# Attention phase: program-order scheduling of the tensor engine in place of manual edges and priorities, with a split softmax epilogue, moved accumulator adds and retimed recurrence lanes

A Trainium2 kernel in Tile, reviewed for correctness before it was run.

## The reference

~~~python
import math
import jax, jax.numpy as jnp
from jax import lax
import numpy as np
D_MODEL = 1024
BATCH = 1
SEQ = 1024
DEPTH = 2
CTX_LEN = 256
GRID_W = 64
D_MIX = D_MODEL
EPS = 1e-6
A_HEADS = 4
A_DK = 128
A_DV = 128
A_QK_WIDTH = A_HEADS * A_DK
A_WIDTH = A_HEADS * A_DV
A_CONV = 5
A_CHUNK = 64
B_HEADS = 4
B_NOPE = 64
B_ROPE = 32
B_V = 64
B_Q_LORA = 192
B_KV_LORA = 128
B_WIDTH = B_HEADS * B_V
B_QBLOCK = 128
ROPE_THETA = 10000.0
C_WIDTH = D_MIX - A_WIDTH - B_WIDTH
C_CONV = 3
IN_SIZES = (A_QK_WIDTH, A_QK_WIDTH, A_WIDTH, A_WIDTH, 2 * A_HEADS, 2 * A_HEADS,
            B_Q_LORA, B_KV_LORA + B_ROPE, B_WIDTH,
            C_WIDTH, C_WIDTH, C_WIDTH, C_WIDTH)
N_IN = sum(IN_SIZES)
kernel_name = "hybrid_parallel_heads_dit_block"
F32 = jnp.float32
def rmsnorm(x, g):
    xf = x.astype(F32)
    y = xf * lax.rsqrt(jnp.mean(xf * xf, axis=-1, keepdims=True) + EPS)
    return (y * g.astype(F32)).astype(x.dtype)
def l2norm(x):
    return x * lax.rsqrt(jnp.sum(x * x, axis=-1, keepdims=True) + EPS)
def dwconv_centred(x, w):
    pad = w.shape[0] // 2
    return lax.conv_general_dilated(
        x, w[:, None, :].astype(x.dtype), window_strides=(1,), padding=[(pad, pad)],
        dimension_numbers=("NWC", "WIO", "NWC"), feature_group_count=x.shape[-1])
def split_in(u):
    idx = [int(i) for i in np.cumsum(IN_SIZES)[:-1]]
    return jnp.split(u, idx, axis=-1)
def gdn_prepare(q, k, v, b_raw, a_raw, conv_w, a_log, dt_bias):
    bn, t, _ = q.shape
    qkv = jax.nn.silu(dwconv_centred(jnp.concatenate([q, k, v], axis=-1), conv_w)).astype(F32)
    q, k, v = jnp.split(qkv, [A_QK_WIDTH, 2 * A_QK_WIDTH], axis=-1)
    q = l2norm(q.reshape(bn, t, A_HEADS, A_DK)) * (A_DK ** -0.5)
    k = l2norm(k.reshape(bn, t, A_HEADS, A_DK))
    v = v.reshape(bn, t, A_HEADS, A_DV)
    beta = jax.nn.sigmoid(b_raw.astype(F32).reshape(bn, t, 2, A_HEADS))
    g = -jnp.exp(a_log.astype(F32)) * jax.nn.softplus(
        a_raw.astype(F32).reshape(bn, t, 2, A_HEADS) + dt_bias.astype(F32))
    return q, k, v, g, beta
def gated_delta_chunked(q, k, v, g, beta, s0):
    bn, t, h, _ = q.shape
    n = t // A_CHUNK
    def to_chunks(a):
        a = jnp.moveaxis(a, 2, 1)
        return a.reshape(bn, h, n, A_CHUNK, *a.shape[3:])
    q, k, v, g, beta = (to_chunks(a) for a in (q, k, v, g, beta))
    gc = jnp.cumsum(g, axis=-1)
    causal = jnp.tril(jnp.ones((A_CHUNK, A_CHUNK), bool))
    strict = jnp.tril(jnp.ones((A_CHUNK, A_CHUNK), F32), -1)
    diff = gc[..., :, None] - gc[..., None, :]
    decay = jnp.where(causal, jnp.exp(jnp.where(causal, diff, 0.0)), 0.0)
    kb = k * beta[..., None]
    lower = jnp.einsum("bhnik,bhnjk->bhnij", kb, k) * decay * strict
    a_mat = jnp.eye(A_CHUNK, dtype=F32) + lower
    u = lax.linalg.triangular_solve(a_mat, v * beta[..., None], left_side=True, lower=True, unit_diagonal=True)
    w = lax.linalg.triangular_solve(a_mat, kb * jnp.exp(gc)[..., None], left_side=True, lower=True,
                                    unit_diagonal=True)
    qk = jnp.einsum("bhnik,bhnjk->bhnij", q, k) * decay
    q_dec = q * jnp.exp(gc)[..., None]
    k_dec = k * jnp.exp(gc[..., -1:] - gc)[..., None]
    g_tot = jnp.exp(gc[..., -1])
    def step(s, xs):
        w_n, u_n, qk_n, qd_n, kd_n, gt_n = xs
        v_new = u_n - jnp.einsum("bhck,bhkv->bhcv", w_n, s)
        o_n = jnp.einsum("bhck,bhkv->bhcv", qd_n, s) + jnp.einsum("bhij,bhjv->bhiv", qk_n, v_new)
        s = s * gt_n[..., None, None] + jnp.einsum("bhck,bhcv->bhkv", kd_n, v_new)
        return s, o_n
    xs = tuple(jnp.moveaxis(a, 2, 0) for a in (w, u, qk, q_dec, k_dec, g_tot))
    s_fin, o = lax.scan(step, s0, xs)
    o = jnp.transpose(o, (1, 0, 3, 2, 4)).reshape(bn, t, h, A_DV)
    return o, s_fin
def gdn_bidir(q, k, v, g, beta, s0_f, s0_b):
    o_f, s_f = gated_delta_chunked(q, k, v, g[:, :, 0], beta[:, :, 0], s0_f)
    rev = lambda a: jnp.flip(a, axis=1)
    o_b, s_b = gated_delta_chunked(rev(q), rev(k), rev(v), rev(g[:, :, 1]), rev(beta[:, :, 1]), s0_b)
    return o_f + rev(o_b), s_f, s_b
def gdn_output(o, z, norm_g):
    bn, t = z.shape[:2]
    o = rmsnorm(o, norm_g).reshape(bn, t, A_WIDTH).astype(z.dtype)
    return o * jax.nn.silu(z)
def axial_rope_tables(rows):
    r = jnp.repeat(jnp.arange(rows), GRID_W)
    col = jnp.tile(jnp.arange(GRID_W), rows)
    n_freq = B_ROPE // 4
    inv_freq = ROPE_THETA ** (-jnp.arange(n_freq, dtype=F32) / n_freq)
    ang = jnp.concatenate([r[:, None] * inv_freq, col[:, None] * inv_freq], axis=-1)
    return jnp.cos(ang)[:, None, :], jnp.sin(ang)[:, None, :]
def rope_2d(x, cos, sin):
    x2 = x.astype(F32).reshape(*x.shape[:-1], B_ROPE // 2, 2)
    x0, x1 = x2[..., 0], x2[..., 1]
    out = jnp.stack([x0 * cos - x1 * sin, x0 * sin + x1 * cos], axis=-1)
    return out.reshape(x.shape).astype(x.dtype)
def mla_queries(q_a, norm_g, w_qb, cos, sin):
    bn, t, _ = q_a.shape
    q = (rmsnorm(q_a, norm_g) @ w_qb).reshape(bn, t, B_HEADS, B_NOPE + B_ROPE)
    if cos is not None:
        q = jnp.concatenate([q[..., :B_NOPE], rope_2d(q[..., B_NOPE:], cos, sin)], axis=-1)
    return q
def mla_keys_values(kv_a, norm_g, w_kvb, cos, sin):
    bn, t, _ = kv_a.shape
    c_kv, k_pe = kv_a[..., :B_KV_LORA], kv_a[..., B_KV_LORA:]
    kv = (rmsnorm(c_kv, norm_g) @ w_kvb).reshape(bn, t, B_HEADS, B_NOPE + B_V)
    k_nope, v = kv[..., :B_NOPE], kv[..., B_NOPE:]
    k_pe = k_pe[:, :, None, :]
    if cos is not None:
        k_pe = rope_2d(k_pe, cos, sin)
    k = jnp.concatenate([k_nope, jnp.broadcast_to(k_pe, (bn, t, B_HEADS, B_ROPE))], axis=-1)
    return k, v
def softmax_attention(q, k, v):
    bn, t, h, dq = q.shape
    nb = t // B_QBLOCK
    scale = dq ** -0.5
    qb = jnp.moveaxis(q.reshape(bn, nb, B_QBLOCK, h, dq), 1, 0)
    def block(q_blk):
        s = jnp.einsum("bqhd,bkhd->bhqk", q_blk, k).astype(F32) * scale
        p = jax.nn.softmax(s, axis=-1).astype(v.dtype)
        return jnp.einsum("bhqk,bkhd->bqhd", p, v)
    o = lax.map(block, qb)
    return jnp.moveaxis(o, 0, 1).reshape(bn, t, h * v.shape[-1])
def conv_branch(h, b_gate, c_gate, z, conv_w):
    return b_gate * dwconv_centred(c_gate * h, conv_w) * jax.nn.silu(z)
def modulate(x, g, shift, scale):
    return rmsnorm(x, g) * (1.0 + scale) + shift
def hybrid_layer(x, ctx, mod_x, mod_c, norm_g, w_in, gdn_conv, gdn_a_log, gdn_dt_bias, gdn_norm_g,
                 mla_q_norm_g, mla_w_qb, mla_kv_norm_g, mla_w_kvb, conv_w, w_out, cos, sin, update_ctx):
    bn = x.shape[0]
    shift_x, scale_x, gate_x = jnp.split(mod_x, 3, axis=-1)
    shift_c, scale_c, gate_c = jnp.split(mod_c, 3, axis=-1)
    hx = modulate(x, norm_g, shift_x, scale_x)
    hc = modulate(ctx, norm_g, shift_c, scale_c)
    (xq, xk, xv, xz_a, xb, xa, xq_a, xkv_a, xz_b, xh, xbg, xcg, xz_c) = split_in(hx @ w_in)
    (cq, ck, cv, cz_a, cb, ca, cq_a, ckv_a, cz_b, ch, cbg, ccg, cz_c) = split_in(hc @ w_in)
    zeros = jnp.zeros((bn, A_HEADS, A_DK, A_DV), F32)
    o_ac, s_f, s_b = gdn_bidir(*gdn_prepare(cq, ck, cv, cb, ca, gdn_conv, gdn_a_log, gdn_dt_bias), zeros, zeros)
    o_ax, _, _ = gdn_bidir(*gdn_prepare(xq, xk, xv, xb, xa, gdn_conv, gdn_a_log, gdn_dt_bias), s_f, s_b)
    a_x = gdn_output(o_ax, xz_a, gdn_norm_g)
    k_c, v_c = mla_keys_values(ckv_a, mla_kv_norm_g, mla_w_kvb, None, None)
    k_x, v_x = mla_keys_values(xkv_a, mla_kv_norm_g, mla_w_kvb, cos, sin)
    q_x = mla_queries(xq_a, mla_q_norm_g, mla_w_qb, cos, sin)
    b_x = softmax_attention(q_x, jnp.concatenate([k_x, k_c], axis=1),
                            jnp.concatenate([v_x, v_c], axis=1)) * jax.nn.silu(xz_b)
    c_x = conv_branch(xh, xbg, xcg, xz_c, conv_w)
    x = x + gate_x * (jnp.concatenate([a_x, b_x, c_x], axis=-1) @ w_out)
    if update_ctx:
        a_c = gdn_output(o_ac, cz_a, gdn_norm_g)
        q_c = mla_queries(cq_a, mla_q_norm_g, mla_w_qb, None, None)
        b_c = softmax_attention(q_c, k_c, v_c) * jax.nn.silu(cz_b)
        c_c = conv_branch(ch, cbg, ccg, cz_c, conv_w)
        ctx = ctx + gate_c * (jnp.concatenate([a_c, b_c, c_c], axis=-1) @ w_out)
    return x, ctx
def setup_inputs(seed: int = 0) -> dict:
    key = jax.random.key(seed)
    ks = jax.random.split(key, 20)
    nrm = lambda k, shape, s: jax.random.normal(k, shape, F32) * s
    x = nrm(ks[0], (BATCH, SEQ, D_MODEL), 1.0)
    c = nrm(ks[1], (BATCH, D_MODEL), 1.0)
    ctx = nrm(ks[2], (BATCH, CTX_LEN, D_MODEL), 1.0)
    c_ctx = nrm(ks[3], (D_MODEL,), 1.0)
    w_ada = nrm(ks[4], (DEPTH, D_MODEL, 3 * D_MODEL), 0.5 * D_MODEL ** -0.5)
    b_ada = nrm(ks[5], (DEPTH, 3 * D_MODEL), 0.02)
    norm_g = 1.0 + nrm(ks[6], (DEPTH, D_MODEL), 0.1)
    w_in = nrm(ks[7], (DEPTH, D_MODEL, N_IN), D_MODEL ** -0.5)
    gdn_conv = nrm(ks[8], (DEPTH, A_CONV, 2 * A_QK_WIDTH + A_WIDTH), A_CONV ** -0.5)
    gdn_a_log = jnp.log(jax.random.uniform(ks[9], (DEPTH, 2, A_HEADS), F32, 1.0, 16.0))
    dt = jnp.exp(jax.random.uniform(ks[10], (DEPTH, 2, A_HEADS), F32, math.log(1e-3), math.log(1e-1)))
    gdn_dt_bias = dt + jnp.log(-jnp.expm1(-dt))
    gdn_norm_g = 1.0 + nrm(ks[11], (DEPTH, A_DV), 0.1)
    mla_q_norm_g = 1.0 + nrm(ks[12], (DEPTH, B_Q_LORA), 0.1)
    mla_w_qb = nrm(ks[13], (DEPTH, B_Q_LORA, B_HEADS * (B_NOPE + B_ROPE)), B_Q_LORA ** -0.5)
    mla_kv_norm_g = 1.0 + nrm(ks[14], (DEPTH, B_KV_LORA), 0.1)
    mla_w_kvb = nrm(ks[15], (DEPTH, B_KV_LORA, B_HEADS * (B_NOPE + B_V)), B_KV_LORA ** -0.5)
    conv_w = nrm(ks[16], (DEPTH, C_CONV, C_WIDTH), C_CONV ** -0.5)
    w_out = nrm(ks[17], (DEPTH, D_MIX, D_MODEL), D_MIX ** -0.5)
    final_norm_g = 1.0 + nrm(ks[18], (D_MODEL,), 0.1)
    return {"x": x, "c": c, "ctx": ctx, "c_ctx": c_ctx, "w_ada": w_ada, "b_ada": b_ada,
            "norm_g": norm_g, "w_in": w_in, "gdn_conv": gdn_conv, "gdn_a_log": gdn_a_log,
            "gdn_dt_bias": gdn_dt_bias, "gdn_norm_g": gdn_norm_g, "mla_q_norm_g": mla_q_norm_g,
            "mla_w_qb": mla_w_qb, "mla_kv_norm_g": mla_kv_norm_g, "mla_w_kvb": mla_w_kvb,
            "conv_w": conv_w, "w_out": w_out, "final_norm_g": final_norm_g}
def reference(x, c, ctx, c_ctx, w_ada, b_ada, norm_g, w_in, gdn_conv, gdn_a_log, gdn_dt_bias, gdn_norm_g,
              mla_q_norm_g, mla_w_qb, mla_kv_norm_g, mla_w_kvb, conv_w, w_out, final_norm_g):
    ROWS = x.shape[1] // GRID_W
    cos, sin = axial_rope_tables(ROWS)
    for l in range(DEPTH):
        mod_x = (jax.nn.silu(c) @ w_ada[l] + b_ada[l])[:, None, :]
        mod_c = jax.nn.silu(c_ctx) @ w_ada[l] + b_ada[l]
        x, ctx = hybrid_layer(x, ctx, mod_x, mod_c, norm_g[l], w_in[l], gdn_conv[l], gdn_a_log[l],
                              gdn_dt_bias[l], gdn_norm_g[l], mla_q_norm_g[l], mla_w_qb[l],
                              mla_kv_norm_g[l], mla_w_kvb[l], conv_w[l], w_out[l], cos, sin,
                              l < DEPTH - 1)
    return rmsnorm(x, final_norm_g)
_drawn_inputs = setup_inputs
def setup_inputs(seed=0):
    import zlib
    import numpy as np
    out = dict(_drawn_inputs(seed))
    spreads = {}
    factors = {'ctx': 4.294,
     'c_ctx': 5.896,
     'gdn_norm_g': 2.864,
     'mla_q_norm_g': 8.0,
     'mla_w_qb': 4.418,
     'mla_kv_norm_g': 8.0}
    for name, (base, spread) in spreads.items():
        noise = np.random.default_rng([zlib.crc32(name.encode()), seed]).standard_normal(out[name].shape)
        drawn = base * np.exp(spread * noise) if base else spread * noise
        out[name] = __import__('jax').numpy.asarray(drawn.astype(out[name].dtype))
    for name, factor in factors.items():
        out[name] = (out[name] * factor).astype(out[name].dtype)
    return out
~~~

## The kernel before

This version passed the check below.

Parts that the change does not touch are left out, as marked.

~~~python
from contextlib import ExitStack
import concourse.bass as bass
import concourse.tile as tile
from concourse import mybir
from concourse._compat import with_exitstack
F32 = mybir.dt.float32
F32R = mybir.dt.float32r
ACTF = mybir.ActivationFunctionType
ALU = mybir.AluOpType
AX = mybir.AxisListType
D = 1024
KD = 8
NT = 10
NX = 8
TOK = 1280
EPS = 1e-6
O_Q, O_K, O_V, O_ZA, O_AB, O_ZB, O_H, O_BG, O_CG, O_ZC = 0, 512, 1024, 1536, 2048, 2416, 2672, 2928, 3184, 3440
N_AB = 368
C_ID, C_SUM, C_UP, C_LO, C_ONE, C_COS, C_SIN, C_END = 0, 128, 160, 288, 416, 544, 672, 800
GROUPS = ((0, 512), (512, 512), (1024, 256))
SEGS = ((0, 2, 1024), (1024, 1030, 256))
PADW = 1288
# ... lines 23 to 43 left out
):
    nc = tc.nc
    DEPTH = w_ada.shape[0]
    sb = ctx.enter_context(tc.tile_pool(name="sb", bufs=1))
    ps = ctx.enter_context(tc.tile_pool(name="ps", bufs=1, space=bass.MemoryType.PSUM))
    dr = ctx.enter_context(tc.tile_pool(name="dr", bufs=1, space=bass.MemoryType.DRAM))
    BUFS = {"B16": 7, "B4": 2, "W8": 2, "T5": 5, "P4": 4, "P2": 7, "sm": 4, "h5": 2, "br": 1, "st": 8}
    def st(shape, tag, dtype=F32, name=None):
        return sb.tile(shape, dtype, tag=tag, name=name or tag, bufs=BUFS[tag])
    def const(shape, name, dtype=F32):
        return sb.tile(shape, dtype, tag=name, name=name, bufs=1)
    def bank():
        return ps.tile([128, 512], F32, tag="b", name="bank", bufs=8)
    def dram(shape, name):
        return dr.tile(shape, F32, tag=name, name=name, bufs=1)
    V, A, P, T, S = nc.vector, nc.scalar, nc.gpsimd, nc.tensor, nc.sync
    def bc(ap, n):
        return ap.unsqueeze(2).to_broadcast([ap.shape[0], ap.shape[1], n])
    def split(raw, hi, lo, eng=V):
        A.activation(out=hi, in_=raw, func=ACTF.Copy)
        eng.tensor_tensor(out=lo, in0=raw, in1=hi.bitcast(F32), op=ALU.subtract)
    def copy_a(out, in_):
        A.activation(out=out, in_=in_, func=ACTF.Copy)
    def mm3(outp, pairs):
        n = len(pairs)
        for q, (lh, rh) in enumerate(pairs):
            ins = T.matmul(outp, lhsT=lh, rhs=rh, start=q == 0, stop=q == n - 1)
        return ins
    def queue_behind(ins, before):
        tc.add_manual_dep(ins.ins, before.ins.name, mybir.DependencyInfo(mybir.DependencyClass.NoSync, mybir.DependencyReason.DATA), reason="order")
    class Sched:
        def __init__(self):
            self.now = 0.0
            self.lanes = []
        def add(self, *gens):
            for g in gens:
                self.lanes.append([self.now, g])
        def pool(self, gens, width):
            it = iter(gens)
            def worker():
                for g in it:
                    yield from g
            self.add(*[worker() for _ in range(width)])
        def tick(self, dt):
            self.now += dt
            for lane in list(self.lanes):
                if lane[0] <= self.now:
                    d = next(lane[1], self)
                    if d is self:
                        self.lanes.remove(lane)
                    else:
                        lane[0] = self.now + (3.0 if d is None else d)
        def until(self, cond):
            n = 0
            while not cond():
                self.tick(1.0)
                n += 1
                assert n < 3000
    sch = Sched()
    class Flags(dict):
        def put(self, key, delay=0.0):
            self[key] = sch.now + delay
        def ok(self, *keys):
            return all(k in self and self[k] <= sch.now for k in keys)
    ccol = st([128, 2, KD], "sm", name="ccol")
    S.dma_start(out=ccol, in_=cvec)
# ... lines 110 to 144 left out
    LY = [dict(A2=const([128, 2, KD], f"A2{l}"), B2=const([128, 2, KD], f"B2{l}"), col=const([128, 102], f"col{l}"),
# ... lines 146 to 149 left out
    class Ada:
# ... lines 151 to 156 left out
        def mm(self, k4, wa, pm):
            for r in range(4):
                T.matmul(pm[32 * r:32 * r + 32, 0:256], lhsT=csl[:, 4 * k4 + r, :], rhs=wa[:, r, :],
                         start=k4 == 0, stop=k4 == 1, tile_position=(0, 32 * r))
        def bias(self, q):
            c0 = 2048 + 256 * q
# ... lines 163 to 185 left out
        def lane(self):
            todo = [(t, q, k4) for t in self.thirds for q in range(4) for k4 in range(2)]
            def get(n):
                wa = st([128, 4, 256], "P4", name="wa")
                self.load(*todo[n], wa)
                return wa
            for n, (t, q, k4) in enumerate(todo):
                if k4 == 0:
                    brow = self.bias(q) if t == 2 else None
# ... lines 195 to 205 left out
    def alloc_h(g):
        n = GROUPS[g][1]
        if g < 2:
            return tuple(st([128, KD, n], "B16", F32R, name=f"h_{w}") for w in ("hi", "lo"))
        hc = st([128, 2, KD, n], "B16", F32R, name="h_c")
        return hc[:, 0], hc[:, 1]
# ... lines 212 to 217 left out
    def x_norm(xt, dst=None, tag="P4"):
# ... lines 219 to 222 left out
        P.tensor_tensor(s2, s2, nhalf[:, 0:1], ALU.pow)
        dst = jk if dst is None else dst
        V.tensor_scalar(dst, xt, s2, None, ALU.mult)
        return dst
    def h_tile(l, i, xn, h):
# ... lines 228 to 230 left out
        for q in range(2):
# ... lines 232 to 235 left out
            for k in range(4):
                kk = 4 * q + k
                A.activation(out=hm[:, k], in_=pt[:, k * 128:(k + 1) * 128], func=ACTF.Identity,
                             scale=y["A2"][:, t, kk:kk + 1], bias=y["B2"][:, t, kk:kk + 1])
            hi, lo = (w[:, 4 * q:4 * q + 4, off:off + 128] for w in h)
            V.tensor_copy(out=hi, in_=hm)
            V.tensor_tensor(out=lo, in0=hm, in1=hi.bitcast(F32), op=ALU.subtract)
            yield 1.0
    A.activation(out=csl[:, :, 0:2].rearrange("p k t -> p t k"), in_=ccol, func=ACTF.Silu)
# ... lines 245 to 266 left out
    for l in range(DEPTH):
        last = l == DEPTH - 1
        n_act = NX if last else NT
        col = LY[l]["col"]
        wm, wmf = [], Flags()
        def load_mla(ahead=2):
            wm.extend(st([128, KD, N_AB], "B16", F32R, name=f"wm_{w}") for w in ("hi", "lo"))
            def get(k2):
                wr = st([128, 2, N_AB], "P4", name="wr")
# ... lines 276 to 278 left out
            for k2 in range(4):
                yield 2.0
                kk = slice(2 * k2, 2 * k2 + 2)
                split(raws.pop(0), wm[0][:, kk], wm[1][:, kk])
                if k2 + ahead < 4:
                    raws.append(get(k2 + ahead))
# ... lines 285 to 296 left out
        def mla_tile(i):
            off = i * 128 - GROUPS[grp(i)][0]
            h_hi, h_lo = hg[grp(i)]
            pm = bank()
            mm3(pm[:, 0:N_AB], [(lh[:, k, off:off + 128], rh[:, k, :]) for lh, rh in ((h_hi, wm[0]), (h_lo, wm[0]), (h_hi, wm[1]))
                                for k in range(KD)])
            V.tensor_copy(out=ab[:, i, :], in_=pm[:, 0:16])
# ... lines 304 to 306 left out
            s1 = st([128, 2], "st", name="s1")
            for q, (a0, a1) in enumerate(((0, 192), (192, 320))):
                A.activation(out=jk[:, 0:a1 - a0], in_=ml[:, a0:a1], func=ACTF.Square, scale=float(a1 - a0) ** -0.5, accum_out=s1[:, q:q + 1])
            P.tensor_scalar(s1, s1, 1.0, EPS, ALU.mult, ALU.add)
            P.tensor_tensor(s1, s1, nhalf[:, 0:2], ALU.pow)
            for q, (a0, a1) in enumerate(((0, 192), (192, 320))):
                V.tensor_scalar(ml[:, a0:a1], ml[:, a0:a1], s1[:, q:q + 1], None, ALU.mult)
            if i < NX:
                rope(ml[:, 320:352].unsqueeze(1), i, 1)
# ... lines 316 to 366 left out
        def parts(n_tok):
            return [(g, t0, n, 2 + t0 if g < 2 else 1030) for g, (t0, n) in enumerate(GROUPS) if t0 < n_tok]
        class Block:
            def __init__(self, c0, n_tok, post0, post1=None):
# ... lines 371 to 376 left out
            def mm(self, g):
                t0, n = GROUPS[g]
                pb = bank()
                for q, (wi, hi) in enumerate(((0, 0), (0, 1), (1, 0))):
                    for k in range(KD):
                        T.matmul(pb[:, 0:n], lhsT=self.w[:, wi, k, :], rhs=hg[g][hi][:, k, :], start=q + k == 0, stop=q == 2 and k == KD - 1)
                    sch.tick(0.0034 * n)
                self.ps[g] = pb
        def borders(pad):
            for a0, a1 in ((0, 2), (1026, 1030), (1286, 1288)):
                P.memset(pad[:, a0:a1], 0.0)
        def conv(pad, taps, hi):
            acc = st([128, PADW], "T5", name="acc")
            r = len(taps) // 2
            A.activation(out=acc[:, 2:hi], in_=pad[:, 2:hi], func=ACTF.Copy, scale=col[:, taps[r]:taps[r] + 1])
            for t, ci in enumerate(taps):
                if t != r:
# ... lines 394 to 396 left out
        KQ = {}
# ... lines 398 to 518 left out
        def prep(i):
# ... lines 520 to 524 left out
            E = st([128, 4, 128], "P2", name="E")
# ... lines 526 to 531 left out
            M = st([128, 4, 128], "P2", name="M")
# ... lines 533 to 542 left out
        def prep_q(i):
            E = st([128, 4, 128], "P2", name="Eq")
# ... lines 545 to 559 left out
        def base_inverse(bt, tiles):
# ... lines 561 to 571 left out
            L = st([128, 32, 32], "T5", name="L")
# ... lines 573 to 575 left out
            N = Mb
# ... lines 577 to 591 left out
        def merge(i, bt, tl):
            while not based.ok(bt):
                yield 1.0
            M = st([128, 4, 128], "P2", name="Mm")
# ... lines 596 to 599 left out
            Z = tt[:, 1024:1152].rearrange("p (h c) -> p h c", h=4)
            N = st([128, 2, 4, 128], "P4", name="N")
# ... lines 602 to 663 left out
        def run_blocks(blocks, hooks):
            n = len(blocks)
            for q in range(n):
                if q in hooks:
                    hooks[q]()
                b = blocks[q]
                for n_g, (g, _, w, _) in enumerate(parts(b.n_tok)):
                    b.mm(g)
                    if n_g == 0 and q > 1 and blocks[q - 2].post1:
                        blocks[q - 2].post1(blocks[q - 2])
                if q + 2 < n:
# ... lines 675 to 707 left out
        def kv_lane(i):
            while len(merged) < NT:
                yield 1.0
            if "c" not in qkv:
                qkv["c"] = [st([128, TOK], "T5", F32R, name=f"ckv{w}") for w in range(2)]
                qkv["pe"] = st([128, TOK], "T5", name="pes")
# ... lines 714 to 726 left out
        act = [i for i in (8, 9, 0, 1, 2, 3, 4, 5, 6, 7) if i < n_act]
        qgs = [g for g in (2, 0, 1) if g < 2 or not last]
        QA, Q = {}, {}
        def q_rows(g):
# ... lines 731 to 752 left out
        def q_head(g, h):
# ... lines 754 to 756 left out
            pq = bank()[:, 0:n]
            mm3(pq, [(wq[:, 0, h], qa[:, 0, 0:n]), (wq[:, 0, h], qa[:, 1, 0:n]), (wq[:, 1, h], qa[:, 0, 0:n]),
                     (wq[:, 2, h], qb[:, 0:n]), (wq[:, 3, h], qb[:, 0:n])])
            qt = st([128, 2, 512], "P4", F32R, name="qt")
            hi, lo = qt[:, 0, 0:n], qt[:, 1, 0:n]
            w = 96 if rot is None else 64
            copy_a(hi[0:w], pq[0:w])
            V.tensor_tensor(out=lo[0:w], in0=pq[0:w], in1=hi[0:w].bitcast(F32), op=ALU.subtract)
            if rot is not None:
                r1 = st([128, 512], "P2", name="r1")
                r2 = st([128, 512], "P2", name="r2")
# ... lines 768 to 770 left out
                copy_a(hi[64:96], r1[64:96])
                P.tensor_tensor(lo[64:96], r1[64:96], hi[64:96].bitcast(F32), ALU.subtract)
            Q[g, h] = dict(qt=qt)
        z2 = [z_block(O_ZA, j, za_d) for j in range(2)]
        bl = [conv_block(nm, h) for nm in ("k", "q") for h in range(4)]
        bl += [c_block(j, q) for j in range(2) for q in range(4)]
        bl += [conv_block("v", h) for h in range(4)]
        bl += [z_block(O_ZA, j, za_d) for j in range(2, 4)] + [z_block(O_ZB, j, zb_d) for j in range(2)]
        todo = [8, 9] * last + [i for i in range(NT) if i < NX or not last]
        def mla_next():
            i = todo.pop(0)
            mla_tile(i)
            sch.tick(3.7)
        def fill(cond):
            while not cond():
                if todo and wmf.ok(0) and hdone.ok(todo[0]):
                    mla_next()
                else:
                    sch.tick(1.0)
                    assert sch.now < 1e4, (l, todo, hdone, wmf)
        free = Flags()
        def adas():
            yield from Ada(l, (2,)).lane()
            if not last:
                yield from Ada(l + 1, (0, 1)).lane()
            free.put("ada")
        if l == 0:
            def x_lane(i):
# ... lines 799 to 801 left out
                yield 2.0
                if grp(i) not in hg:
                    hg[grp(i)] = alloc_h(grp(i))
                yield from h_tile(0, i, xt, hg[grp(i)])
                hdone.put(i, 1.0)
            ml = load_mla(4)
            x4.append(load_x(0, 1))
            next(ml)
            x4 += [load_x(0, i) for i in range(2, 4)]
            S.dma_start(out=cst[:, C_UP:C_END], in_=cst_in[:, C_UP:C_END])
            ends = []
            for t in (0, 1):
                for hf in range(2):
                    pms = [bank(), bank()]
                    for k4 in range(2):
# ... lines 817 to 819 left out
                        if k4 == 0:
                            for e in ends:
                                next(e, None)
                    ends = [ad.close(t, 2 * hf + j, pms[j]) for j in range(2)]
                    for e in ends:
                        next(e)
                    if t == 1 and hf == 0:
                        x_norm(x4[0], x4[0], "T5")
            for e in ends:
                next(e, None)
            next(ml)
            next(ml)
            hg[0] = alloc_h(0)
            for i in range(4):
                for j in ((1, 2), (3,), (), ())[i]:
                    x_norm(x4[j], x4[j], "T5")
                for _ in h_tile(0, i, x4[i], hg[0]):
                    next(ml, None)
                hdone.put(i)
                if i == 1:
# ... lines 840 to 859 left out
        bl[1].load()
        if not last:
            for b in z2:
                b.mm(1)
                b.post_g(b, 1)
            fill(lambda: hdone.ok(8, 9))
        for q, b in enumerate(z2):
            g = parts(n_tok_a)[-1][0]
            b.mm(g)
            bl[q].split()
            b.post_g(b, g)
        bl[2].load()
        if not last:
            vectors(l + 1)
        fill(lambda: not todo)
        def start_prep_q():
            def lane():
# ... lines 877 to 887 left out
        def start_merge():
            todo_m = list(merges)
            def worker(first):
                while todo_m:
                    if first or (len(based) == 3 and free.ok("ada", "q")):
                        yield from todo_m.pop(0)
                    else:
# ... lines 895 to 898 left out
        sch.add(gates_())
        if last:
            sch.add(adas())
        run_blocks(bl, {4: start_prep, 5: start_base, 9: start_prep_q, 8: start_merge, 21: start_kv})
# ... lines 903 to 907 left out
        vt = st([128, 8, 512], "B16", name="vt")
        vx = vt[:, 0:5].rearrange("p a (b f) -> p (a b) f", b=2)
        def v_tile(i):
            cs = slice(i * 128, (i + 1) * 128)
            pv = bank()
            wv = wk[:, :, 256:512]
            mm3(pv[:, 0:256], ((ckv[0][:, cs], wv[:, 0]), (ckv[1][:, cs], wv[:, 0]), (ckv[0][:, cs], wv[:, 1])))
            copy_a(vx[:, i], pv[:, 0:256])
        def k_pair(h0):
            ws = wk[:, :, 64 * h0:64 * h0 + 128]
            for g in (2, 0, 1):
                t0, n = GROUPS[g]
                cs = slice(t0, t0 + n)
                pk = bank()
                mm3(pk[:, 0:n], ((ws[:, 0], ckv[0][:, cs]), (ws[:, 0], ckv[1][:, cs]), (ws[:, 1], ckv[0][:, cs])))
                for r in range(2):
                    h = h0 + r
                    hi, lo = (kh[:, h, cs], kl[:, h, cs]) if g < 2 else (kc[:, 0, h, :], kc[:, 1, h, :])
                    pr = pk[64 * r:64 * r + 64, 0:n]
                    copy_a(hi[0:64], pr)
                    V.tensor_tensor(out=lo[0:64], in0=pr, in1=hi[0:64].bitcast(F32), op=ALU.subtract)
                    copy_a(hi[64:97], pes[64:97, cs])
                    (V if h < 2 else P).tensor_tensor(out=lo[64:96], in0=pes[64:96, cs], in1=hi[64:96].bitcast(F32), op=ALU.subtract)
        def a_keys(g):
            return [8, 9] if g == 2 else list(range(NT))
        def key_tile(h, kt):
            if kt < NX:
                return kh[:, h, kt * 128:(kt + 1) * 128], kl[:, h, kt * 128:(kt + 1) * 128]
            return kc[:, 0, h, (kt - NX) * 128:(kt - NX + 1) * 128], kc[:, 1, h, (kt - NX) * 128:(kt - NX + 1) * 128]
        def a_max(u):
            g = u["g"]
            m = GROUPS[g][1] // 128
            nm = u["nm"] = st([128, 8], "st", name="nm")
            for j in range(m):
                for r in range(2):
                    h = 2 * u["pair"] + r
                    mx = st([128, 4], "st", name="mx")
                    for gk, (t0, n) in enumerate(GROUPS):
                        if g == 2 and gk < 2:
                            continue
                        pb = bank()
                        T.matmul(pb[:, 0:n], lhsT=Q[g, h]["qt"][0:96, 0, j * 128:(j + 1) * 128],
                                 rhs=kh[0:96, h, t0:t0 + n] if gk < 2 else kc[0:96, 0, h, :], start=True, stop=True)
                        V.tensor_reduce(mx[:, gk:gk + 1], pb[:, 0:n], AX.X, ALU.max)
                        if gk < 2:
                            yield
                    V.tensor_reduce(nm[:, r * m + j:r * m + j + 1], mx[:, 2 if g == 2 else 0:3], AX.X, ALU.max, negate=True)
                    yield
        def a_shift(u):
            m = GROUPS[u["g"]][1] // 128
            pn = bank()
            T.transpose(pn[0:2 * m, 0:128], u["nm"][:, 0:2 * m], ident)
            rw = st([8, 128], "h5", F32R, name="rw")
            copy_a(rw[0:2 * m], pn[0:2 * m, 0:128])
            for r, gh in enumerate(heads(u)):
                S.dma_start(out=Q[gh]["qt"][96:97, 0, 0:128 * m].bitcast(F32).rearrange("p (j t) -> p j t", j=m), in_=rw[r * m:(r + 1) * m].bitcast(F32))
        def a_scores(u, kts, filler):
            g, pair = u["g"], u["pair"]
            n = GROUPS[g][1]
            pts = [st([128, 2, 512], "T5", name="probT") for _ in range(2)]
            for kk, kt in enumerate(kts):
                for r in range(2):
                    h = 2 * pair + r
                    qt = Q[g, h]["qt"]
                    hi, lo = key_tile(h, kt)
                    pb = bank()[:, 0:n]
                    u["last"] = mm3(pb, [(hi[0:97], qt[0:97, 0, 0:n]), (hi[0:96], qt[0:96, 1, 0:n]), (lo[0:96], qt[0:96, 0, 0:n])])
                    A.activation(out=pts[r][:, kk, 0:n], in_=pb, func=ACTF.Exp)
                    sch.tick(0.0014 * n)
                    filler()
            return pts
        def a_pv(u, kts, pts, after=None):
            g, pair = u["g"], u["pair"]
            n = GROUPS[g][1]
            keys = a_keys(g)
            if "po" not in u:
                u["po"] = bank()
            with tc.high_priority(offset=400):
                for kk, kt in enumerate(kts):
                    for r in range(2):
                        hh = 2 * pair + r
                        ins = T.matmul(u["po"][64 * r:64 * r + 64, 0:n], lhsT=vx[:, kt, hh * 64:hh * 64 + 64], rhs=pts[r][:, kk, 0:n],
                                 start=kt == keys[0], stop=kt == keys[-1], tile_position=(0, 64 * r))
                        if after is not None:
                            queue_behind(ins, after)
            for r in range(2):
                acc = vt[:, 5 + r, 0:n]
                ab_ = [pts[r][:, kk, 0:n] for kk in range(2)]
                if kts[0] == keys[0]:
                    ins = [(ab_[0], ab_[1])]
                else:
                    ins = [(acc, ab_[0]), (acc, ab_[1])]
                for a0, a1 in ins:
                    if r:
                        P.tensor_tensor(acc, a0, a1, ALU.add)
                    else:
                        V.tensor_tensor(out=acc, in0=a0, in1=a1, op=ALU.add)
        def a_out(u):
            g, pair = u["g"], u["pair"]
            t0, n = GROUPS[g]
            zb = st([128, 512], "P2", name="zb")[:, 0:n]
            S.dma_start(out=zb, in_=zb_d[pair, :, t0:t0 + n])
            yield 1.5
            sm = bank()[:, 0:n]
            for r in range(2):
                T.matmul(sm[64 * r:64 * r + 64], lhsT=cst[:, C_ONE:C_ONE + 64], rhs=vt[:, 5 + r, 0:n], start=True, stop=True,
                         tile_position=(0, 64 * r))
            rc = vt[:, 7, 0:n]
            V.reciprocal(out=rc, in_=sm)
            V.tensor_tensor(out=rc, in0=u["po"][:, 0:n], in1=rc, op=ALU.mult)
            P.tensor_tensor(zb, zb, rc, ALU.mult)
            S.dma_start(out=bx_d[pair, :, t0:t0 + n], in_=zb)
        order = ([8, 9] + list(range(8)), [9, 8] + list(range(7, -1, -1)))
        ring = [st([128, 8, 4, 128], "B16", name=f"ring{q}") for q in range(2)]
        rpos = {"n": 0}
        def rslot():
            rpos["n"] = (rpos["n"] + 1) % 14
            return ring[rpos["n"] // 8][:, rpos["n"] % 8]
        seen = {}
        recurred = Flags()
        def recur(d):
            Sd = ring[1][:, 6 + d]
            def load(i):
                ld = {}
                for nm, src in (("vr", vr_d[i]), ("n", nn_d[i, :, d]), ("kt", kt_d[i])):
                    ld[nm] = rslot()
                    S.dma_start(out=ld[nm], in_=src)
                if i < n_act:
                    ld["qk"] = rslot()
                    S.dma_start(out=ld["qk"], in_=qk_d[i, :, d])
                    if i != order[d][0]:
                        ld["qd"] = rslot()
                        S.dma_start(out=ld["qd"], in_=row_d[1, i * 8 + g0:i * 8 + g0 + 4, :].partition_broadcast(128))
                return ld
            g0 = 4 * d
            nxt = None
            for s, i in enumerate(order[d]):
                if nxt is None:
                    while not merged.ok(i):
                        yield 1.0
                    nxt = load(i)
                    yield 3.0
                ld = nxt
                nxt = None
                need_o = i < n_act
                qd = ld.get("qd")
                X = ld["vr"]
                if s:
                    p3 = bank().rearrange("p (h f) -> p h f", h=4)
                    for h in range(4):
                        T.matmul(p3[:, h], lhsT=kq("k", h, i), rhs=Sd[:, h], start=True, stop=True)
                    for h in range(4):
                        V.scalar_tensor_tensor(out=X[:, h], in0=p3[:, h], scalar=negeg[:, i, g0 + h:g0 + h + 1], in1=X[:, h],
                                               op0=ALU.mult, op1=ALU.add)
                    if need_o:
                        qsrc = KQ["q"][0][:, :, i * 128:(i + 1) * 128] if i < NX else KQ["q"][1][:, :, (i - NX) * 128:(i - NX + 1) * 128]
                        P.tensor_tensor(qd, qd, qsrc, ALU.mult)
                    yield 2.8
                v3 = bank().rearrange("p (h f) -> p h f", h=4)
                for h in range(4):
                    T.matmul(v3[:, h], lhsT=ld["n"][:, h], rhs=X[:, h], start=True, stop=True)
                vd = st([128, 4, 128], "P2", name="vd")
                V.tensor_tensor(out=vd, in0=v3, in1=bc(bd[:, i, g0:g0 + 4], 128), op=ALU.mult)
                if need_o:
                    vv = ld["vr"]
                    for h in range(4):
                        A.activation(out=vv[:, h], in_=v3[:, h], func=ACTF.Copy, scale=bco[:, i, g0 + h:g0 + h + 1])
                yield 2.6
                d3 = bank().rearrange("p (h f) -> p h f", h=4)
                for h in range(4):
                    T.matmul(d3[:, h], lhsT=ld["kt"][:, h], rhs=vd[:, h], start=True, stop=True)
                if need_o:
                    o3 = bank().rearrange("p (h f) -> p h f", h=4)
                    for h in range(4):
                        if s:
                            T.matmul(o3[:, h], lhsT=qd[:, h], rhs=Sd[:, h], start=True, stop=False)
                        T.matmul(o3[:, h], lhsT=ld["qk"][:, h], rhs=vv[:, h], start=not s, stop=True)
                if s:
                    for h in range(4):
                        V.scalar_tensor_tensor(out=Sd[:, h], in0=Sd[:, h], scalar=gtot[:, i, g0 + h:g0 + h + 1], in1=d3[:, h],
                                               op0=ALU.mult, op1=ALU.add)
                else:
                    V.tensor_copy(out=Sd, in_=d3)
                if need_o:
                    ot = st([128, 4, 128], "P2", name="ot")
                    if i in seen:
                        S.dma_start(out=ot, in_=o_d[i])
                        V.tensor_tensor(out=ot, in0=o3, in1=ot, op=ALU.add)
                    else:
                        copy_a(ot, o3)
                    S.dma_start(out=o_d[i], in_=ot)
                    seen[i] = True
                if s + 1 < NT and merged.ok(order[d][s + 1]):
                    nxt = load(order[d][s + 1])
                yield 2.0
            recurred.put(d)
        sch.add(recur(0), recur(1))
        units = [dict(g=g, pair=p) for g in qgs for p in range(2)]
        def heads(u):
            return [(u["g"], 2 * u["pair"] + r) for r in range(2)]
        def warm(u, vs):
            for g, h in heads(u):
                q_head(g, h)
            sch.tick(2.4)
            mg = a_max(u)
            for i in vs:
                for _ in range(2):
                    next(mg, None)
                v_tile(i)
                sch.tick(0.8)
            for _ in mg:
                sch.tick(0.25)
            a_shift(u)
        k_pair(0)
        sch.tick(1.7)
        sch.until(lambda: qgs[0] in QA)
        warm(units[0], range(8 if last else NT))
        k_pair(2)
        sch.tick(1.7)
        if last:
            for i in (8, 9):
                v_tile(i)
            sch.tick(0.8)
        else:
            warm(units[1], ())
# ... lines 1133 to 1137 left out
        def load_wo():
            while not recurred.ok(0, 1):
                yield 1.0
            for nm, src in (("gate_x", LY[l]["gate"][0]), ("gate_c", final_norm_g if last else LY[l]["gate"][1])):
                gates.append(st([128, D], "B4", name=nm))
                S.dma_start(out=gates[-1], in_=src.partition_broadcast(128))
# ... lines 1144 to 1156 left out
        def finish(i):
# ... lines 1158 to 1186 left out
            for q in range(2):
                pw = bank()
                wh, wl = wo[q]
                mm3(pw, [(mix[:, a_, k], w_[:, k]) for a_, w_ in ((0, wh), (1, wh), (0, wl)) for k in range(KD)])
                cs = slice(512 * q, 512 * q + 512)
                tm = st([128, 512], "P2", name="tm")
                V.tensor_tensor(out=tm, in0=pw, in1=gates[0 if i < NX else 1][:, cs], op=ALU.mult)
                V.tensor_tensor(out=xt[:, cs], in0=xt[:, cs], in1=tm, op=ALU.add)
                if last:
                    if q == 0:
                        sf = st([128, 2], "st", name="sf")
                    A.activation(out=tm, in_=xt[:, cs], func=ACTF.Square, scale=D ** -0.5, accum_out=sf[:, q:q + 1])
            if not last:
                S.dma_start(out=xs_d[i], in_=xt)
                return
            V.scalar_tensor_tensor(out=sf[:, 0:1], in0=sf[:, 0:1], scalar=EPS, in1=sf[:, 1:2], op0=ALU.add, op1=ALU.add)
            P.tensor_tensor(sf[:, 0:1], sf[:, 0:1], nhalf[:, 0:1], ALU.pow)
            for q in range(2):
                cs = slice(512 * q, 512 * q + 512)
                V.scalar_tensor_tensor(out=xt[:, cs], in0=xt[:, cs], scalar=sf[:, 0:1], in1=gates[1][:, cs], op0=ALU.mult, op1=ALU.mult)
                S.dma_start(out=out[0, i * 128:(i + 1) * 128, cs], in_=xt[:, cs])
        done, hdone, zpre = {}, Flags(), []
        fg = [finish(i) for i in act]
        hg.clear()
        def ahead(q):
            for lag in (2, 1, 0):
                if 0 <= q - lag < n_act:
                    next(fg[q - lag], None)
        def h_lane(i, nl):
            xn = x_norm(done[i], done[i] if i in act[6:9] else None)
            yield 2.0
            while grp(i) == 1 and not wof.ok(1):
                yield 1.0
            if grp(i) not in hg:
                hg[grp(i)] = alloc_h(grp(i))
            yield from h_tile(nl, i, xn, hg[grp(i)])
            hdone.put(i, 1.0)
        sch.add(load_wo())
        prev = None
        for x_, u in enumerate(units):
            keys = a_keys(u["g"])
            steps = [keys[q:q + 2] for q in range(0, len(keys), 2)]
            nxt = units[x_ + 1] if (1 if last else 2) <= x_ + 1 < nu else None
            if nxt:
                mg = a_max(nxt)
            def filler():
                if nxt and (len(steps) == 1 or 1 <= q <= 3):
                    for _ in range(6 if len(steps) == 1 else 2):
                        if next(mg, u) is not u:
                            sch.tick(0.25)
            for q, kts in enumerate(steps):
                if nxt and q == 0:
                    sch.until(lambda: nxt["g"] in QA)
                    for gh in heads(nxt):
                        q_head(*gh)
                    sch.tick(2.4)
                    if nxt["pair"] == 1 and nxt["g"] == 0:
                        sch.add(q_rows(1))
                if nxt and q == 4:
                    a_shift(nxt)
                pts = a_scores(u, kts, filler)
                if prev:
                    a_pv(*prev, after=u["last"])
                    if prev[0] is not u:
                        sch.add(a_out(prev[0]))
                        for gh in heads(prev[0]):
                            Q.pop(gh)
                    sch.tick(0.0035 * GROUPS[prev[0]["g"]][1])
                prev = (u, kts, pts)
                if nxt and len(steps) == 1:
                    for _ in mg:
                        pass
                    a_shift(nxt)
                if x_ == nu - 1 and q in (1, 3):
                    sch.until(lambda: len(recurred) == 2)
                    ahead(q // 2)
        a_pv(*prev)
        sch.add(a_out(prev[0]))
        Q.clear()
        ahead(2)
        sch.tick(1.8)
        sch.until(lambda: wof.ok(0))
        for q in range(3, n_act + 3):
            ahead(q)
            next(fg[q - 3], None)
            if q < n_act + 2:
                sch.tick(10.4)
            if last:
                continue
            if q > n_act:
                zpre.append(split_w(zr))
            if n_act <= q < n_act + 2:
                zr = load_w(l + 1, O_ZA + 128 * (q - n_act))
            if q == n_act + 2:
                wof.put(1)
            sch.add(h_lane(act[q - 3], l + 1))
_OUTS = [((1, 1024, 1024), 'float32')]
def _constants():
    import numpy as np
    a = np.zeros((128, C_END), np.float32)
    a[:, C_ID:C_ID + 128] = np.eye(128)
    a[:, C_UP:C_UP + 128] = np.triu(np.ones((128, 128)))
    a[:, C_LO:C_LO + 128] = np.tril(np.ones((128, 128)))
    a[:, C_ONE:C_ONE + 128] = 1.0
    r = np.repeat(np.arange(16), 64).astype(np.float32)
    w = np.tile(np.arange(64), 16).astype(np.float32)
# ... lines 1293 to 1301 left out
def _layout(inputs):
# ... lines 1303 to 1311 left out
    rows[:, 76] = np.tile(inputs["mla_q_norm_g"][:, 128:192], (1, 2))
# ... lines 1313 to 1330 left out
def kernel(**inputs):
    import numpy as _np
    import concourse.bacc as _bacc
    import concourse.tile as _tile
    from concourse import mybir as _mybir
    from concourse.bass_utils import run_bass_kernel_spmd as _run
    nc = _bacc.Bacc("TRN2", target_bir_lowering=False, num_devices=1)
    arrays, args = {}, []
    for name, a in _layout(inputs).items():
        arrays[f"in_{name}_dram"] = a
        args.append(nc.dram_tensor(f"in_{name}_dram", a.shape, _mybir.dt.from_np(a.dtype), kind="ExternalInput").ap())
    for i, (shape, dtype) in enumerate(_OUTS):
        dt = _mybir.dt.from_np(_np.dtype(dtype))
        args.append(nc.dram_tensor(f"out_{i}_dram", shape, dt, kind="ExternalOutput").ap())
    with _tile.TileContext(nc, schedule_with_timeline_sim=True) as tc:
        kernel_body(tc, *args)
    r = _run(nc, [arrays], core_ids=[0])
# ... lines 1348 to 1350 left out
~~~

## The change

The change puts every tensor-engine instruction of the attention and recurrence phase into traced order with `tc.manual_schedule`. This replaces the per-matmul ordering edges and the raised priority on the probability-times-value products. The epilogue `a_out` becomes an explicit two-part generator: its gate load is issued early, and its sum, reciprocal and store run one score step later. Most softmax-denominator adds move to GpSimd, and the recurrence lanes get longer gaps so that their operands are ready when the tensor engine reaches them.

~~~diff
--- before.py
+++ after.py
@@ -66,12 +66,9 @@
         A.activation(out=out, in_=in_, func=ACTF.Copy)
     def mm3(outp, pairs):
         n = len(pairs)
         for q, (lh, rh) in enumerate(pairs):
-            ins = T.matmul(outp, lhsT=lh, rhs=rh, start=q == 0, stop=q == n - 1)
-        return ins
-    def queue_behind(ins, before):
-        tc.add_manual_dep(ins.ins, before.ins.name, mybir.DependencyInfo(mybir.DependencyClass.NoSync, mybir.DependencyReason.DATA), reason="order")
+            T.matmul(outp, lhsT=lh, rhs=rh, start=q == 0, stop=q == n - 1)
     class Sched:
         def __init__(self):
             self.now = 0.0
             self.lanes = []
@@ -970,45 +967,42 @@
                     h = 2 * pair + r
                     qt = Q[g, h]["qt"]
                     hi, lo = key_tile(h, kt)
                     pb = bank()[:, 0:n]
-                    u["last"] = mm3(pb, [(hi[0:97], qt[0:97, 0, 0:n]), (hi[0:96], qt[0:96, 1, 0:n]), (lo[0:96], qt[0:96, 0, 0:n])])
+                    mm3(pb, [(hi[0:97], qt[0:97, 0, 0:n]), (hi[0:96], qt[0:96, 1, 0:n]), (lo[0:96], qt[0:96, 0, 0:n])])
                     A.activation(out=pts[r][:, kk, 0:n], in_=pb, func=ACTF.Exp)
                     sch.tick(0.0014 * n)
                     filler()
             return pts
-        def a_pv(u, kts, pts, after=None):
+        def a_pv(u, kts, pts):
             g, pair = u["g"], u["pair"]
             n = GROUPS[g][1]
             keys = a_keys(g)
             if "po" not in u:
                 u["po"] = bank()
-            with tc.high_priority(offset=400):
-                for kk, kt in enumerate(kts):
-                    for r in range(2):
-                        hh = 2 * pair + r
-                        ins = T.matmul(u["po"][64 * r:64 * r + 64, 0:n], lhsT=vx[:, kt, hh * 64:hh * 64 + 64], rhs=pts[r][:, kk, 0:n],
-                                 start=kt == keys[0], stop=kt == keys[-1], tile_position=(0, 64 * r))
-                        if after is not None:
-                            queue_behind(ins, after)
+            for kk, kt in enumerate(kts):
+                for r in range(2):
+                    hh = 2 * pair + r
+                    T.matmul(u["po"][64 * r:64 * r + 64, 0:n], lhsT=vx[:, kt, hh * 64:hh * 64 + 64], rhs=pts[r][:, kk, 0:n],
+                             start=kt == keys[0], stop=kt == keys[-1], tile_position=(0, 64 * r))
             for r in range(2):
                 acc = vt[:, 5 + r, 0:n]
                 ab_ = [pts[r][:, kk, 0:n] for kk in range(2)]
                 if kts[0] == keys[0]:
                     ins = [(ab_[0], ab_[1])]
                 else:
                     ins = [(acc, ab_[0]), (acc, ab_[1])]
                 for a0, a1 in ins:
-                    if r:
+                    if kts[-1] == keys[-1] and r == 0:
+                        V.tensor_tensor(out=acc, in0=a0, in1=a1, op=ALU.add)
+                    else:
                         P.tensor_tensor(acc, a0, a1, ALU.add)
-                    else:
-                        V.tensor_tensor(out=acc, in0=a0, in1=a1, op=ALU.add)
         def a_out(u):
             g, pair = u["g"], u["pair"]
             t0, n = GROUPS[g]
             zb = st([128, 512], "P2", name="zb")[:, 0:n]
             S.dma_start(out=zb, in_=zb_d[pair, :, t0:t0 + n])
-            yield 1.5
+            yield
             sm = bank()[:, 0:n]
             for r in range(2):
                 T.matmul(sm[64 * r:64 * r + 64], lhsT=cst[:, C_ONE:C_ONE + 64], rhs=vt[:, 5 + r, 0:n], start=True, stop=True,
                          tile_position=(0, 64 * r))
@@ -1016,8 +1010,9 @@
             V.reciprocal(out=rc, in_=sm)
             V.tensor_tensor(out=rc, in0=u["po"][:, 0:n], in1=rc, op=ALU.mult)
             P.tensor_tensor(zb, zb, rc, ALU.mult)
             S.dma_start(out=bx_d[pair, :, t0:t0 + n], in_=zb)
+            yield
         order = ([8, 9] + list(range(8)), [9, 8] + list(range(7, -1, -1)))
         ring = [st([128, 8, 4, 128], "B16", name=f"ring{q}") for q in range(2)]
         rpos = {"n": 0}
         def rslot():
@@ -1061,9 +1056,9 @@
                                                op0=ALU.mult, op1=ALU.add)
                     if need_o:
                         qsrc = KQ["q"][0][:, :, i * 128:(i + 1) * 128] if i < NX else KQ["q"][1][:, :, (i - NX) * 128:(i - NX + 1) * 128]
                         P.tensor_tensor(qd, qd, qsrc, ALU.mult)
-                    yield 2.8
+                    yield 3.4
                 v3 = bank().rearrange("p (h f) -> p h f", h=4)
                 for h in range(4):
                     T.matmul(v3[:, h], lhsT=ld["n"][:, h], rhs=X[:, h], start=True, stop=True)
                 vd = st([128, 4, 128], "P2", name="vd")
@@ -1071,9 +1066,9 @@
                 if need_o:
                     vv = ld["vr"]
                     for h in range(4):
                         A.activation(out=vv[:, h], in_=v3[:, h], func=ACTF.Copy, scale=bco[:, i, g0 + h:g0 + h + 1])
-                yield 2.6
+                yield 3.0
                 d3 = bank().rearrange("p (h f) -> p h f", h=4)
                 for h in range(4):
                     T.matmul(d3[:, h], lhsT=ld["kt"][:, h], rhs=vd[:, h], start=True, stop=True)
                 if need_o:
@@ -1101,8 +1096,10 @@
                     nxt = load(order[d][s + 1])
                 yield 2.0
             recurred.put(d)
         sch.add(recur(0), recur(1))
+        in_order = tc.manual_schedule(engines={mybir.EngineType.PE})
+        in_order.__enter__()
         units = [dict(g=g, pair=p) for g in qgs for p in range(2)]
         def heads(u):
             return [(u["g"], 2 * u["pair"] + r) for r in range(2)]
         def warm(u, vs):
@@ -1221,9 +1218,9 @@
                 hg[grp(i)] = alloc_h(grp(i))
             yield from h_tile(nl, i, xn, hg[grp(i)])
             hdone.put(i, 1.0)
         sch.add(load_wo())
-        prev = None
+        prev = ending = None
         for x_, u in enumerate(units):
             keys = a_keys(u["g"])
             steps = [keys[q:q + 2] for q in range(0, len(keys), 2)]
             nxt = units[x_ + 1] if (1 if last else 2) <= x_ + 1 < nu else None
@@ -1245,11 +1242,15 @@
                 if nxt and q == 4:
                     a_shift(nxt)
                 pts = a_scores(u, kts, filler)
                 if prev:
-                    a_pv(*prev, after=u["last"])
+                    if ending:
+                        next(ending)
+                        ending = None
+                    a_pv(*prev)
                     if prev[0] is not u:
-                        sch.add(a_out(prev[0]))
+                        ending = a_out(prev[0])
+                        next(ending)
                         for gh in heads(prev[0]):
                             Q.pop(gh)
                     sch.tick(0.0035 * GROUPS[prev[0]["g"]][1])
                 prev = (u, kts, pts)
@@ -1260,11 +1261,15 @@
                 if x_ == nu - 1 and q in (1, 3):
                     sch.until(lambda: len(recurred) == 2)
                     ahead(q // 2)
         a_pv(*prev)
-        sch.add(a_out(prev[0]))
+        ending = a_out(prev[0])
+        next(ending)
         Q.clear()
         ahead(2)
+        sch.tick(2.0)
+        next(ending)
+        in_order.__exit__(None, None, None)
         sch.tick(1.8)
         sch.until(lambda: wof.ok(0))
         for q in range(3, n_act + 3):
             ahead(q)
~~~

## The check

The check is the build for the chip, then a run in the instruction-level simulator with its race detector on. The run must end, and the outputs must be finite and agree with the reference within bounds. The ways it can end:

A. it passes
B. a data race: two accesses to the same memory (SBUF, PSUM or DRAM) that nothing orders, a PSUM bank conflict among them
C. a semaphore race: a wait that different increments can meet, or an increment or clear that is not ordered with a wait and can change what the wait sees
D. deadlock or hang: instructions wait on each other for ever, whether the build finds the cycle, the simulator stops, or the run times out
E. NaN or inf turns up in an output or on the way
F. wrong values: finite, but they differ from the reference by more than the check allows
G. a read of memory that was never written or still holds another tile's data, or an access out of bounds
H. the build refuses the kernel: no space, an operand or instruction that the hardware rules do not allow, or a check of the builder such as low-precision accumulation
I. the chip stops the program with an error

## The review, before the run

**Least trusted place: in-order PE against slot allocation.** Between `in_order.__enter__()` and `in_order.__exit__`, no PE instruction may pass an earlier one. Each tag is also first-written in code order. The build can therefore deadlock if the traced order overcommits a tag and the slot is freed by a later PE instruction, or by work that depends on one, that the stalled one blocks. The counts per tag follow.

- **PSUM, 8 banks.** `po` lives from the first `a_pv` of a unit to the second half of `a_out`. `next(ending)` precedes the next unit's first `a_pv`, so one `po` is live at a time. Score, `a_max`, `q_head`, `p3`, `v3`, `d3` and `o3` banks are all consumed before the next yield. Eight is ample.
- **T5, 5 slots.** `a_scores` takes two `probT` tiles while the previous pair waits for `a_pv`, so four are live. `ckv` and `pes` have their last visible use in `k_pair(2)` or the final `v_tile`, before any scores. If a hidden tile made six, the second `probT` would wait for the previous `a_pv`. PE could still pass the remaining score groups, because only a few banks stay held, and would reach that `a_pv`.
- **P4, 4 slots.** There are two `qt` for the current unit and two for the next. Those of the unit before are last read in `a_scores`, which is already traced. The total is four.
- **P2, 7 slots.** The tiles are `zb`, one `vd` per lane, and transient `ot`, `r1`, `r2` and `tm`. `zb` is held somewhat longer than before, which still fits.
- **st, 8 slots.** One `nm` and one or two `mx` are live, plus small statistics.
- **B16, 7 slots.** From the visible shapes, the two rings, `vt`, and probably the key and query buffers fill it. `load_wo` waits for `recurred`, by which point the ring accesses are traced.

The bodies of `q_rows`, `load_wo` and most of `finish` are not shown. A PE instruction there that needs an overcommitted slot is a remaining route to deadlock.

**Softmax accumulators `vt[:, 5 + r]`.** `sm` reads them in the second half of `a_out`. The next unit overwrites them in its `kts[0] == keys[0]` add. The loop runs `next(ending)` and then `a_pv(*prev)`, so the read is traced first. For the one-step context units, u0's epilogue ends at x=2, q=0, before `a_pv(u1)`. u1's ends at q=1, before u2's first `a_pv`. Tile orders the GpSimd-to-Vector handover on the last step.

**Generator protocol.** `a_out` now ends in `yield`, so the second `next` does not raise. The final unit has five steps, so no older `ending` is lost when the last one is created.

**`bx_d` before use.** `ahead(0..2)` touches tiles 8, 9, 0 in the first layer and 0, 1, 2 in the last. Their groups' epilogues are already traced. The final epilogue is traced before `ahead(3)`, so group-1 tiles are safe.

**Recurrence ring.** Each lane takes at most 5 slots per step out of 14. The loads alternate between lanes, so a load reuses only slots that its own lane has finished. Both lanes get the same longer yields, 3.4 and 3.0, so their relative skew does not grow. `sch.until(lambda: len(recurred) == 2)` still gates `finish`.

**B4.** The slower recurrence moves the gate loads later, which is the safer direction.

**Engines and operands.** The adds moved to GpSimd read and write only SBUF (`pts`, `vt`). The two `po` halves use partitions 0–63 and 64–127, which the Trainium skill's PSUM page treats as independent because zero regions are per bank and quadrant. Dtypes and shapes do not change.

**Numerics.** The same sums are taken in the same order, on other engines.

**Removed names.** `queue_behind`, `after` and `u["last"]` have no remaining visible use. The `mm3` return value is no longer read.

**Chances:** A 0.64, B 0.03, C 0.01, D 0.20, E 0.01, F 0.03, G 0.02, H 0.05, I 0.01.

Forecast: A

## The result

The version passed the check. It also gave the right result on a Trainium2 chip.

## An earlier try

An earlier version of this change produced NaN or inf:

~~~text
NonfiniteError: vt_5652 has 30784 nonfinite elements, 46.97265625%
~~~

From that version to this one:

~~~diff
--- before.py
+++ after.py
@@ -986,34 +986,38 @@
                              start=kt == keys[0], stop=kt == keys[-1], tile_position=(0, 64 * r))
             for r in range(2):
                 acc = vt[:, 5 + r, 0:n]
                 ab_ = [pts[r][:, kk, 0:n] for kk in range(2)]
                 if kts[0] == keys[0]:
                     ins = [(ab_[0], ab_[1])]
                 else:
                     ins = [(acc, ab_[0]), (acc, ab_[1])]
                 for a0, a1 in ins:
-                    P.tensor_tensor(acc, a0, a1, ALU.add)
+                    if kts[-1] == keys[-1] and r == 0:
+                        V.tensor_tensor(out=acc, in0=a0, in1=a1, op=ALU.add)
+                    else:
+                        P.tensor_tensor(acc, a0, a1, ALU.add)
         def a_out(u):
             g, pair = u["g"], u["pair"]
             t0, n = GROUPS[g]
             zb = st([128, 512], "P2", name="zb")[:, 0:n]
             S.dma_start(out=zb, in_=zb_d[pair, :, t0:t0 + n])
-            yield 4.0
+            yield
             sm = bank()[:, 0:n]
             for r in range(2):
                 T.matmul(sm[64 * r:64 * r + 64], lhsT=cst[:, C_ONE:C_ONE + 64], rhs=vt[:, 5 + r, 0:n], start=True, stop=True,
                          tile_position=(0, 64 * r))
             rc = vt[:, 7, 0:n]
             V.reciprocal(out=rc, in_=sm)
             V.tensor_tensor(out=rc, in0=u["po"][:, 0:n], in1=rc, op=ALU.mult)
             P.tensor_tensor(zb, zb, rc, ALU.mult)
             S.dma_start(out=bx_d[pair, :, t0:t0 + n], in_=zb)
+            yield
         order = ([8, 9] + list(range(8)), [9, 8] + list(range(7, -1, -1)))
         ring = [st([128, 8, 4, 128], "B16", name=f"ring{q}") for q in range(2)]
         rpos = {"n": 0}
         def rslot():
             rpos["n"] = (rpos["n"] + 1) % 14
             return ring[rpos["n"] // 8][:, rpos["n"] % 8]
         seen = {}
         recurred = Flags()
         def recur(d):
@@ -1209,19 +1213,19 @@
             xn = x_norm(done[i], done[i] if i in act[6:9] else None)
             yield 2.0
             while grp(i) == 1 and not wof.ok(1):
                 yield 1.0
             if grp(i) not in hg:
                 hg[grp(i)] = alloc_h(grp(i))
             yield from h_tile(nl, i, xn, hg[grp(i)])
             hdone.put(i, 1.0)
         sch.add(load_wo())
-        prev = None
+        prev = ending = None
         for x_, u in enumerate(units):
             keys = a_keys(u["g"])
             steps = [keys[q:q + 2] for q in range(0, len(keys), 2)]
             nxt = units[x_ + 1] if (1 if last else 2) <= x_ + 1 < nu else None
             if nxt:
                 mg = a_max(nxt)
             def filler():
                 if nxt and (len(steps) == 1 or 1 <= q <= 3):
                     for _ in range(6 if len(steps) == 1 else 2):
@@ -1233,36 +1237,43 @@
                     for gh in heads(nxt):
                         q_head(*gh)
                     sch.tick(2.4)
                     if nxt["pair"] == 1 and nxt["g"] == 0:
                         sch.add(q_rows(1))
                 if nxt and q == 4:
                     a_shift(nxt)
                 pts = a_scores(u, kts, filler)
                 if prev:
+                    if ending:
+                        next(ending)
+                        ending = None
                     a_pv(*prev)
                     if prev[0] is not u:
-                        sch.add(a_out(prev[0]))
+                        ending = a_out(prev[0])
+                        next(ending)
                         for gh in heads(prev[0]):
                             Q.pop(gh)
                     sch.tick(0.0035 * GROUPS[prev[0]["g"]][1])
                 prev = (u, kts, pts)
                 if nxt and len(steps) == 1:
                     for _ in mg:
                         pass
                     a_shift(nxt)
                 if x_ == nu - 1 and q in (1, 3):
                     sch.until(lambda: len(recurred) == 2)
                     ahead(q // 2)
         a_pv(*prev)
-        sch.add(a_out(prev[0]))
+        ending = a_out(prev[0])
+        next(ending)
         Q.clear()
         ahead(2)
+        sch.tick(2.0)
+        next(ending)
         in_order.__exit__(None, None, None)
         sch.tick(1.8)
         sch.until(lambda: wof.ok(0))
         for q in range(3, n_act + 3):
             ahead(q)
             next(fg[q - 3], None)
             if q < n_act + 2:
                 sch.tick(10.4)
             if last:
~~~

## Which parts matter

Each of these was run through the same check:

- the change without its part at lines 70 to 974 (from `ins = T.matmul(outp, lhsT=lh, rhs=rh, start=q == 0, stop=q == n - 1)`) of the kernel before: passed the check
- the change without its part at lines 1001 to 1010 (from `if r:`) of the kernel before: passed the check

## Why

**Epilogue against the next unit's accumulators.** `a_out` reads `vt[:, 5 + r, 0:n]` in its second half. The next unit overwrites the same bytes in its first `a_pv`, under `if kts[0] == keys[0]`. Dependency tracking keeps whichever of the two is traced first in front, so traced order decides the value. In this version that order is fixed in code: `next(ending)`, then `ending = None`, then `a_pv(*prev)`. No lane time enters into it.

**What the earlier try shows.** There `a_out` was a `sch` lane with `yield 4.0`. Call T the scheduler time at `sch.add(a_out(prev[0]))` in the last unit's step q = 0, with n = 512, taking `nu` as the number of units.

- `sch.tick(0.0035 * ...)` adds 1.79 and runs the first half, so the lane resumes no earlier than T + 5.79.
- Step q = 1 ticks 4 × 0.0014 × 512 = 2.87. The last unit has `nxt` None, so `filler` adds nothing and time reaches T + 4.66.
- `a_pv` for key tiles 0 and 1 is then traced and overwrites both accumulators. The following 1.79 tick, at T + 6.45, traces the sum.

So the previous unit was divided by a sum over two key tiles of another unit, while the score shift had been taken over all keys. Where every exponential there underflows, the sum is 0 and `V.reciprocal` gives inf.

The reported count fits. The percentage implies 65536 = 128 × 512 elements, and 30784 = 64 × 481. `sm` has 64 equal rows per head, so 481 of 1024 head-token columns are bad.

In 512-token units with `nxt`, eight ticks of 0.25 in `filler` bring q = 1 to T + 6.66, and the old lane was in time there. In the kernel before, with `yield 1.5`, the lane was due at T + 3.29 and resumed at the score tick to T + 3.94, before T + 4.66. Its order rested on that margin.

**Small slips that would break it (not run).** Tracing `a_pv(*prev)` before `next(ending)` would overwrite the sums of every unit but the last before they are read. Without the final `yield` in `a_out`, the second bare `next(ending)` would raise StopIteration.

**Engine of the adds.** The run with the old placement (`if r:`) passed; it also kept `yield 1.5`, a value that a bare `next` ignores. Moving adds between GpSimd and Vector is therefore not needed for correctness. The operands are in SBUF and the sums are the same.

**Removed edges.** The run that kept the code at lines 70 to 974 passed as well. `a_pv` takes no `after` in this version, so that run only shows the removed helper to be dead code.

**In-order tensor engine.** `manual_schedule` opens after `recur` is added and closes after the last `next(ending)`. One `po` is live at a time. `probT` needs four of five T5 slots and `qt` four of four P4 slots. The build found no cycle and the run ended.

**Recurrence ring.** Loads take at most five of 14 slots per lane and step. Two five-slot loads by one lane in a row, with the reads of the other lane's five still untraced, would take 15 positions in all and write over the other lane's first slot. Both lanes carry the same yields (3.4, 3.0, 2.0), which favours alternation. This order still rests on lane times.

**Not settled.** No run leaves out the manual order or the longer recurrence yields, so their need is unknown. No run combines the old lane with any single repair. The zero-sum step is inferred from the count, not read from a dump of `sm`.

## On a chip

The version also gave the right result on a Trainium2 chip, so a simulator pass alone is not the only evidence here. The chip run bears on real engine timing: the Trainium skill's page on PSUM says that two engines on one bank and quadrant at once raise an error and can give wrong data, a conflict that the check's race detector also looks for. No count of chip runs is shown.

## The review in hindsight

The forecast was right. The deciding step was: "The loop runs `next(ending)` and then `a_pv(*prev)`, so the read is traced first." By the tick count above, the earlier try broke at this hazard, when the same read was left to a lane timer.

The place named as least trusted, in-order issue against slot allocation, did not fail in any run shown. The weight of 0.20 on deadlock was caution over bodies that could not be read. The slot counts for `po`, `probT` and `qt` were enough for the visible part.

One real gap is small. The review treated the epilogue's order as one check among several and gave E 0.01. It did not note that the kernel before held that order only through `yield 1.5` against 2.87 ticks of scores, nor that a slip there could give inf through a zero denominator. The ring paragraph came closer, since it said that equal yields keep the lanes from drifting, but it did not work out that two loads in a row need 15 of 14 slots. Its statement that a load reuses only its own lane's slots does not hold: with alternating five-slot loads, four of the five reused slots are the other lane's, whose reads are already traced.

## What to carry to other kernels

When a helper generator reads a buffer that later traced code overwrites, check that its resumption is traced before the overwrite. If a simulated clock decides it, add up the ticks on every trip, above all the last one, where filler work is missing. Automatic dependency tracking keeps the traced order faithfully, so a late read gets the new data without any race report. Here an explicit `next` before the overwrite removed the dependence on time. A nonfinite count that divides by a broadcast width may point at the operand that was broadcast.
